# A change to a kernel

A Trainium2 kernel in Tile. Each change is traced through the code before it is run; then its result is given, and at the end why.

## The inputs

From the reference program:

~~~python
D_MODEL = 1024
BATCH = 1
SEQ = 1024
DEPTH = 2
GRID_W = 64
CHUNK = 128
Q_BLOCK = 128
D_A = D_MODEL // 2
H_A = 8
HD_A = D_A // H_A
D_B = D_MODEL // 2
HEAD_DIM = 64
H_B = D_B // HEAD_DIM
KV_HEADS = 2
Q_PER_KV = H_B // KV_HEADS
D_KV = KV_HEADS * HEAD_DIM
ROPE_AXIS_DIM = HEAD_DIM // 2
ROPE_THETA = 10000.0
EPS = 1e-6
SPLITS = (D_A, D_A, D_A, D_B, D_KV, D_KV, D_B)
D_IN = sum(SPLITS)
D_MIX = D_A + D_B
DEPTH_2 = 1
N_MIXERS = 4
NORM_EPS = 1e-6
GLA_HEADS = 4
GLA_DK = D_MODEL // 2
GLA_DV = D_MODEL
GLA_RANK = 16
GLA_TAU = 16.0
GLA_CHUNK = 64
GLA_IN = 2 * GLA_DK + 2 * GLA_DV + GLA_RANK
RWKV_HEAD = 64
RWKV_HEADS = D_MODEL // RWKV_HEAD
RWKV_DECAY_RANK = 64
RWKV_A_RANK = 64
RWKV_GATE_RANK = 128
RWKV_GN_EPS = 64e-5
RWKV_SHIFT_MIXES = 6
SB_HEADS = 16
SB_HEAD_DIM = D_MODEL // SB_HEADS
SB_BLOCK = 128
ML_HEADS = 4
ML_DK = D_MODEL // 2
ML_DV = D_MODEL
ML_CHUNK = 64
ML_IN = 2 * ML_DK + 2 * ML_DV + 2 * ML_HEADS
FFN_DIM = 2816
CONV_WIDTH = 3
def setup_inputs(seed=0):
    out = dict(first_inputs(seed))
    for name, value in second_inputs(seed + 1).items():
        if name != "x":
            out[name + "_2"] = value
    return out
def setup_inputs(seed=0):
    import zlib
    import numpy as np
    out = dict(_drawn_inputs(seed))
    spreads = {}
    factors = {'ln_a_b': 2.915,
     'q_norm_g': 8.0,
     'k_norm_g': 8.0,
     'l0_norm1_2': 3.939,
     'l0_gla_b_alpha_2': 3.648,
     'l0_gla_out_norm_2': 8.0,
     'l0_norm2_2': 6.1,
     'l0_ffn_conv_b_2': 6.28,
     'final_norm_2': 2.891}
    for name, (base, spread) in spreads.items():
        noise = np.random.default_rng([zlib.crc32(name.encode()), seed]).standard_normal(out[name].shape)
        drawn = base * np.exp(spread * noise) if base else spread * noise
        out[name] = jnp.asarray(drawn.astype(out[name].dtype))
    for name, factor in factors.items():
        out[name] = (out[name] * factor).astype(out[name].dtype)
    return out
~~~

## The kernel

This version passes the check below.

~~~python
from contextlib import ExitStack
import numpy as np
import concourse.bass as bass
import concourse.tile as tile
from concourse import mybir
F32 = mybir.dt.float32
F32R = mybir.dt.float32r
U32 = mybir.dt.uint32
AF = mybir.ActivationFunctionType
ALU = mybir.AluOpType
AX = mybir.AxisListType
PSUM = bass.MemoryType.PSUM
DRAM = bass.MemoryType.DRAM
EPS = 1e-6
NT = 8
KT = 8
FT = 22
N_WARM = 20
ALPHA, SB = 3, 1
FG, DEC = 3, 0
W5 = (87, 88, 91, 92, 93)
def build(tc, a):
    nc = tc.nc
    seq = [0]
    def T(pool, shape, tag, dt=F32, bufs=None):
        seq[0] += 1
        return pool.tile(shape, dt, tag=tag, name=f"{tag}_{seq[0]}", bufs=bufs)
    def opened(stack, name, side="left"):
        return stack.enter_context(tc.tile_pool(name=name, bufs=1, side=side, reuse_waits="tile"))
    def opened_psum(stack, name):
        return stack.enter_context(tc.tile_pool(name=name, bufs=1, space=PSUM, reuse_waits="tile"))
    def tt(out, in0, in1, op, eng=None):
        (eng or nc.vector).tensor_tensor(out=out, in0=in0, in1=in1, op=op)
    def stt(out, in0, scalar, in1, op0, op1):
        nc.vector.scalar_tensor_tensor(out=out, in0=in0, scalar=scalar, in1=in1, op0=op0, op1=op1)
    def mm(out, lhsT, rhs, start, stop):
        nc.tensor.matmul(out, lhsT, rhs, start=start, stop=stop)
    def act(out, in_, func, **kw):
        nc.scalar.activation(out=out, in_=in_, func=func, **kw)
    def load(out, in_):
        nc.sync.dma_start(out=out, in_=in_)
    def split(hi, lo, src, on_act=False):
        if on_act:
            nc.scalar.copy(hi, src)
        else:
            nc.vector.tensor_copy(hi, src)
        tt(lo, src, hi, ALU.subtract)
    top = ExitStack()
    top.enter_context(tc.manual_schedule(engines={mybir.EngineType.PE}))
    cst = opened(top, "cst")
    dram = top.enter_context(tc.tile_pool(name="dram", bufs=1, space=DRAM))
    ident = T(cst, [128, 128], "ident")
    load(ident, a["cst"][:, 0:128])
    identr = T(cst, [128, 128], "identr", F32R)
    nc.vector.tensor_copy(identr, ident)
    nhalf = T(cst, [128, 8], "nhalf")
    nc.vector.memset(nhalf, -0.5)
    def rstd_of(ss, n=1):
        v = T(cst, [128, n], f"ve{n}", bufs=4)
        nc.vector.tensor_scalar(out=v, in0=ss, scalar1=EPS, scalar2=None, op0=ALU.add)
        r = T(cst, [128, n], f"rs{n}", bufs=4)
        tt(r, v, nhalf[:, 0:n], ALU.pow, nc.gpsimd)
        return r
    def bcast(p, src, n, tag, bufs=1):
        t = T(p, [128, n], tag, bufs=bufs)
        load(t, src.broadcast_to([128, n]))
        return t
    xpool = opened(top, "xpool")
    def big(i, dt=F32R):
        return T(xpool, [128, 8192], f"X{i}", dt)
    def hT_half(i):
        return big(i).rearrange("p (s k t) -> p s k t", s=2, k=KT)
    class Weights:
        def __init__(self, names, p, p5, n5):
            self.p, self.p5, self.n5 = p, p5, n5
            self.chunks = [a[m][i] for m in names for i in range(a[m].shape[0])]
            self.done = []
            self.at = 0
        def get(self, n=1, ahead=4, on_act=False):
            i, self.at = self.at, self.at + n
            self.fill(ahead, on_act)
            return self.done[i:i + n]
        def fill(self, ahead, on_act=False):
            while len(self.done) < min(self.at + ahead, len(self.chunks)):
                i = len(self.done)
                raw = T(self.p, [128, 1024], "raw", bufs=2)
                load(raw, self.chunks[i])
                if i < 62 and (i - 62) % 8 > 2 or i in W5:
                    w = T(self.p5, [128, 2, 1024], "w5", F32R, bufs=5)
                else:
                    w = T(self.p, [128, 2, 1024], "w", F32R, bufs=3)
                split(w[:, 0], w[:, 1], raw, on_act)
                self.done.append(w)
    def to_T(src, dst, c0, ps_pool, n, k0=0):
        for j in range(0, n, 4):
            ps = T(ps_pool, [128, 4, 128], "tr", bufs=2)
            for k in range(4):
                nc.tensor.transpose(ps[:, k], src[:, (j + k) * 128:(j + k + 1) * 128], ident)
            split(dst[:, 0, k0 + j:k0 + j + 4, c0:c0 + 128],
                  dst[:, 1, k0 + j:k0 + j + 4, c0:c0 + 128], ps, on_act=True)
    def norm_scale(xt, xn, g, junk=None):
        ss = T(cst, [128, 1], "ss", bufs=4)
        act(xn if junk is None else junk, xt, AF.Square, scale=1.0 / 32, accum_out=ss)
        r = rstd_of(ss)
        stt(xn, xt, r, g, ALU.mult, ALU.mult)
    def steps3(ps, L, R, ks, first, last):
        for k in ks:
            mm(ps, L(k, 0), R(k, 0), k == first, False)
            mm(ps, L(k, 0), R(k, 1), False, False)
            mm(ps, L(k, 1), R(k, 0), False, k == last)
    def mm3(ps, L, R, n):
        steps3(ps, L, R, range(n), 0, n - 1)
    def stat(hT, t):
        h, c = hT[t // 4], (t % 4) * 128
        return lambda k, s: h[:, s, k, c:c + 128]
    def wcols(ws, ncol):
        per = 1024 // ncol
        v = [w.rearrange("p s (k c) -> p s k c", c=ncol) for w in ws]
        return lambda k, s: v[k // per][:, s, k % per, :]
    def tok(src, t):
        return src[t * 128:(t + 1) * 128, :]
    class Norms:
        def __init__(self, src, g, tile=None, ps_pool=None, ahead=2):
            self.src, self.g, self.tile, self.ps, self.ahead = src, g, tile, ps_pool, ahead
            self.raw, self.ready, self.at, self.hT = [], [], 0, []
        def fetch(self, xt=None):
            xt = self.tile("xt") if xt is None else xt
            load(xt, tok(self.src, len(self.raw)))
            self.raw.append(xt)
        def start(self, xn=None, junk=None):
            t = len(self.ready)
            if t < NT:
                if t == len(self.raw):
                    self.fetch()
                xn = self.tile("xn") if xn is None else xn
                norm_scale(self.raw[t], xn, self.g, junk)
                self.ready.append(xn)
        def turn(self, j):
            if self.at % 4 == 0 and j == 0:
                self.hT.append(hT_half(self.at // 4))
            t = self.at
            to_T(self.ready[t][:, 512 * j:], self.hT[t // 4], (t % 4) * 128, self.ps, 4, 4 * j)
            self.at += j
        def next(self):
            if self.at == NT:
                return
            while len(self.ready) < min(NT, self.at + self.ahead):
                self.start()
            self.turn(0)
            self.turn(1)
            self.start()
    x_cur = a["x"]
    sW = ExitStack()
    pW = opened(top, "pW")
    W = Weights(["w_in0", "w_out0", "w_in1", "w_out1", "gla_w_in", "gla_w_out", "w_up", "w_down"],
                pW, opened(sW, "pW5"), 94)
    g_pre = T(cst, [128, 1024], "gpre")
    norms = Norms(x_cur, g_pre)
    for l in range(2):
        sP = ExitStack()
        psL = opened_psum(sP, f"psA{l}")
        def tr(dt=F32):
            return T(psL, [128, 4, 128], "tr", dt, bufs=2)
        x_new = T(dram, [1024, 1024], f"x{l}")
        q_d = T(dram, [1024, 512], f"q{l}")
        y_d = T(dram, [1024, 512], f"y{l}")
        gb_d = T(dram, [512, 1024], f"gb{l}")
        sE = ExitStack()
        pE = opened(sE, f"pE{l}", "right")
        vn = [T(pE, [128, NT, 512], f"vn{s}", F32R) for s in range(2)]
        sN = ExitStack()
        pN = opened(sN, f"pN{l}", "right")
        norms.tile, norms.ps = lambda tag: T(pN, [128, 1024], tag, bufs=2), psL
        if l == 0:
            norms.fetch()
            load(g_pre, a["pre_g"][0:1, :].broadcast_to([128, 1024]))
            warm = tr()
            for _ in range(N_WARM):
                mm(warm[:, 0], ident, ident, True, True)
            norms.start()
            ws = W.get(4, 0, True)
            norms.start()
            norms.next()
        else:
            norms.start()
            norms.start()
            ws = W.get(4)
        hT = norms.hT
        lng = bcast(pE, a["ln_a_g"][l:l + 1, :], 512, "lng")
        lnb = bcast(pE, a["ln_a_b"][l:l + 1, :], 512, "lnb")
        sb = T(pE, [128, 8], "sb")
        load(sb, a["sb"][l])
        def token_block(ws, ncol, use, after=None, mid=None):
            for t in range(NT):
                ps = T(psL, [128, 512], "mm", bufs=6)[:, 0:ncol]
                for ks in (range(0, 4), range(4, KT)):
                    steps3(ps, stat(hT, t), wcols(ws, ncol), ks, 0, KT - 1)
                    if mid is not None and ks[0] == 0:
                        mid(t)
                use(t, ps)
                if after is not None:
                    after(t)
        def use_v(t, ps):
            st = T(pE, [128, 6], "bn", bufs=2)
            nc.vector.bn_stats(out=st, in_=ps)
            mv = T(pE, [128, 2], "mv", bufs=2)
            nc.vector.bn_aggr(out=mv, in_=st)
            r = rstd_of(mv[:, 1:2])
            v1 = T(pE, [128, 512], "t1", bufs=4)
            stt(v1, ps, mv[:, 0:1], lng, ALU.subtract, ALU.mult)
            stt(v1, v1, r, lnb, ALU.mult, ALU.add)
            split(vn[0][:, t], vn[1][:, t], v1, on_act=True)
        token_block(ws, 512, use_v, lambda t: t >= l and norms.next(), lambda t: l == t == 0 and norms.next())
        sN.close()
        sY = ExitStack()
        pY = opened(sY, f"pY{l}", "right")
        yA = T(pY, [128, NT, 512], "yA")
        wsT = W.get()[0]
        def spatial(h):
            ps = T(psL, [128, 512], "mm", bufs=6)
            mm3(ps, lambda k, s: wsT[:, s, h * 128:h * 128 + 128],
                lambda k, s: vn[s][:, :, h * 64:h * 64 + 64], 1)
            act(yA[:, :, h * 64:h * 64 + 64], ps.rearrange("p (c d) -> p c d", d=64),
                AF.Identity, bias=sb[:, h:h + 1])
        late = []
        def use_g(t, ps):
            th = T(pE, [128, 512], "t1", bufs=4)
            act(th, ps, AF.Tanh, scale=0.5)
            stt(th, th, 1.0, ps, ALU.add, ALU.mult)
            late.append((t, th))
            if t >= 2:
                while late:
                    i, x = late.pop(0)
                    stt(yA[:, i], x, 0.5, yA[:, i], ALU.mult, ALU.mult)
        def after_g(t):
            if t == 1:
                for h in range(8):
                    spatial(h)
        token_block(W.get(4), 512, use_g, after_g)
        def use_u(t, ps):
            tt(yA[:, t], ps, yA[:, t], ALU.mult)
            load(tok(y_d, t), yA[:, t])
        token_block(W.get(4), 512, use_u)
        sY.close()
        sE.close()
        sR = ExitStack()
        pR = opened(sR, f"pR{l}")
        Kst = T(pR, [128, 2, 2, 1024], "K", F32R)
        V = T(pR, [128, NT, 2, 192], "V", F32R)
        sT_ = ExitStack()
        pT = opened(sT_, f"pT{l}", "right")
        cs = T(cst, [128, 1024], "gpost").rearrange("p (j t d) -> p j t d", j=2, t=NT)
        load(cs, a["rope"])
        tab = T(pT, [128, 2, 2, NT, 64], "tab")
        for i, nm, sc in ((1, "k_norm_g", 1.0), (0, "q_norm_g", 0.125)):
            g = bcast(pT, a[nm][l:l + 1, :], 64, "g64")
            gsw = T(pT, [128, 64], "gsw")
            gv, sv = (x.rearrange("p (b u i) -> p b u i", u=2, i=16) for x in (g, gsw))
            for u in range(2):
                nc.vector.tensor_copy(sv[:, :, u], gv[:, :, 1 - u])
            for j, x in enumerate((g, gsw)):
                stt(tab[:, i, j], cs[:, j], sc, x.unsqueeze(1).broadcast_to([128, NT, 64]), ALU.mult, ALU.mult)
        def rope(dst, ps, n, i, t):
            sq = T(pT, [128, n * 64], f"sq{n}", bufs=n // 4 or 1)
            act(sq, ps, AF.Square, scale=0.125)
            hv = lambda x: x.rearrange("p (h d) -> p h d", d=64)
            s = T(pT, [128, n], f"s{n}", bufs=2)
            nc.vector.tensor_reduce(out=s, in_=hv(sq), axis=AX.X, op=ALU.add)
            r = rstd_of(s, n)
            qn = T(pT, [128, n * 64], f"qn{n}", bufs=2)
            tt(hv(qn), hv(ps), r.unsqueeze(2).broadcast_to([128, n, 64]), ALU.mult)
            tt(hv(dst), hv(qn), tab[:, i, 0, t].unsqueeze(1).broadcast_to([128, n, 64]), ALU.mult)
            w4 = lambda x: x.rearrange("p (h b u i) -> p h b u i", b=2, u=2, i=16)
            st4 = tab[:, i, 1, t].rearrange("p (b u i) -> p b u i", u=2, i=16)
            for u in range(2):
                tt(w4(sq)[:, :, :, u, :], w4(qn)[:, :, :, 1 - u, :],
                   st4[:, :, u, :].unsqueeze(1).broadcast_to([128, n, 2, 16]), ALU.mult, nc.gpsimd)
            tt(dst, dst, sq, ALU.add)
        kds = {}
        def use_kv(t, ps):
            vv = ps[:, 128:256].rearrange("p (v d) -> p v d", d=64)
            nc.scalar.copy(V[:, t, :, 0:64], vv)
            tt(V[:, t, :, 64:128], vv, V[:, t, :, 0:64], ALU.subtract)
            nc.scalar.copy(V[:, t, :, 128:192], V[:, t, :, 0:64])
            kr = T(pT, [128, 128], "kr")
            rope(kr, ps[:, 0:128], 2, 1, t)
            kd = kds[t] = T(pT, [128, 2, 128], "kd", F32R, bufs=3)
            split(kd[:, 0], kd[:, 1], kr)
        def turn_k(t):
            kd = kds.pop(t)
            pk = tr(F32R)[:, 0:2]
            for s in range(2):
                nc.tensor.transpose(pk[:, s], kd[:, s], identr)
            for v in range(2):
                for e in range(2):
                    nc.scalar.copy(Kst[64 * e:64 * e + 64, :, v, t * 128:t * 128 + 128], pk[64 * v:64 * v + 64])
        token_block(W.get(2), 256, use_kv, lambda t: turn_k(t - 2) if t >= 2 else None)
        qTs, qss = {}, {}
        def use_q(t, ps):
            qr = T(pT, [128, 512], "t1", bufs=2)
            rope(qr, ps, 8, 0, t)
            if t == 0:
                qss[0] = T(pT, [128, 8, 2, 64], "qs", F32R)
                split_q(0, qr)
            else:
                load(tok(q_d, t), qr)
        def split_q(qt, q):
            split(qss[qt][:, :, 0], qss[qt][:, :, 1], q.rearrange("p (h d) -> p h d", d=64))
        def prep_turn(g):
            qt, kv = divmod(g, 2)
            qT = qTs[g] = T(pR, [128, 4, 128], "qT", F32R, bufs=2)
            pq = tr(F32R)
            for k in range(4):
                nc.tensor.transpose(pq[:, k], qss[qt][:, 4 * kv + k].rearrange("p s d -> p (s d)"), identr)
            nc.scalar.copy(qT, pq)
        token_block(W.get(4), 512, use_q, lambda t: kds and turn_k(min(kds)))
        ws = W.get(4)
        def gate_b(u, ps, th):
            hf, j = 1 - u // 4, u % 4
            for k in range(0, KT, 2):
                steps3(ps, wcols(ws[j:j + 1], 128), lambda k, s: hT[hf][:, s, k, :], range(k, k + 2), 0, KT - 1)
                if k < KT - 2:
                    yield
            act(th, ps, AF.Tanh, scale=0.5)
            stt(th, th, 1.0, ps, ALU.add, ALU.mult)
            load(gb_d[j * 128:(j + 1) * 128, hf * 512:hf * 512 + 512], th)
            yield
        for u in range(6):
            for _ in gate_b(u, T(psL, [128, 512], "mm", bufs=6), T(pT, [128, 512], "t1", bufs=2)):
                pass
            if u in (1, 2):
                prep_turn(u - 1)
        sT_.close()
        sP.close()
        sB = ExitStack()
        psL = opened_psum(sB, f"psB{l}")
        pB = opened(sB, f"pB{l}", "right")
        pQ = opened(sB, f"pQ{l}", "right")
        g_post = bcast(cst, a["post_g"][l:l + 1, :], 1024, "gpost")
        g_pre = bcast(cst, a["pre_g"][1:2, :] if l == 0 else a["norm1"], 1024, "gpre")
        XB = big(1, F32).rearrange("p (u k) -> p u k", u=8)
        qf, ya = XB[:, 7, 0:512], XB[:, 7, 512:1024]
        count = [0, 0]
        Ps, gbs, pos, yTs = {}, {}, {}, {}
        def prep_load(qt):
            gbs[qt] = T(pB, [128, 4, 128], "gb", bufs=2)
            for j in (0, 2):
                load(gbs[qt][:, j:j + 2], gb_d[128 * j:128 * j + 256, qt * 128:qt * 128 + 128]
                     .rearrange("(j p) t -> p j t", p=128))
            if qt:
                load(qf, tok(q_d, qt))
                qss[qt] = T(pQ, [128, 8, 2, 64], "qs", F32R)
                split_q(qt, qf)
        def scores(g):
            qt, kv = divmod(g, 2)
            sm = T(pQ, [128, 4], "sm", bufs=3)
            P = {}
            for hh in (0, 2, 1, 3):
                ps = T(psL, [128, 1024], "S", bufs=2)
                for c in range(2):
                    for s in range(2):
                        mm(ps[:, 512 * c:512 * c + 512], qTs[g][:, hh],
                           Kst[:, s, kv, 512 * c:512 * c + 512], s == 0, s == 1)
                    if c == 0:
                        yield
                nm = T(pQ, [128, 1], "nm", bufs=4)
                nc.vector.reduce_max(out=nm, in_=ps, axis=AX.X, negate=True)
                P[hh] = XB[:, count[1] % 7]
                count[1] += 1
                act(P[hh], ps, AF.Exp, bias=nm, accum_out=sm[:, hh:hh + 1])
                if hh == 3:
                    ri = T(pQ, [128, 4], "ri", bufs=3)
                    nc.vector.reciprocal(ri, sm)
                    rb = T(pQ, [128, 4, 64], "rb")
                    nc.vector.tensor_copy(rb, ri.unsqueeze(2).broadcast_to([128, 4, 64]))
                    Ps[g] = P, rb
                yield
        def turn(g, u):
            qt, kv = divmod(g, 2)
            P, rb = Ps[g]
            pr, k2 = divmod(u, 4)
            ptr = tr().rearrange("p (k e) t -> p k e t", k=2)
            for k in range(2):
                for e in range(2):
                    kt = 2 * k2 + k
                    nc.tensor.transpose(ptr[:, k, e], P[pr + 2 * e][:, kt * 128:kt * 128 + 128], ident)
            PT = XA[:, count[0] % 8]
            count[0] += 1
            split(PT[:, 0], PT[:, 1], ptr, on_act=True)
            return PT
        def gate(g):
            qt, kv = divmod(g, 2)
            rb = Ps[g][1]
            pr_ = tr()[:, 0:2]
            for j in range(2):
                nc.tensor.transpose(pr_[:, j], rb[:, 2 * j:2 * j + 2].rearrange("p h d -> p (h d)"), ident)
            gr = gbs[qt][:, 2 * kv:2 * kv + 2]
            stt(gr, gr, 0.5, pr_, ALU.mult, ALU.mult)
        def attend(g, u, PT):
            qt, kv = divmod(g, 2)
            pr, k2 = divmod(u, 4)
            if k2 == 0:
                pos[pr] = T(psL, [128, 512], "po", bufs=1)[:, 0:256]
            po = pos[pr]
            for k in range(2):
                kt = 2 * k2 + k
                for s in range(2):
                    mm(po, V[:, kt, kv, pr * 64:pr * 64 + 128], PT[:, s, k].rearrange("p h t -> p (h t)"),
                       kt == 0 and s == 0, kt == 7 and s == 1)
            if k2 == 3:
                mine, other = slice(64 * pr, 64 * pr + 64), slice(64 - 64 * pr, 128 - 64 * pr)
                ol = T(pB, [128, 256], "ol")
                nc.scalar.copy(ol[mine], po[other])
                tt(ol[mine], po[mine], ol[mine], ALU.add)
                gr = gbs[qt][mine, 2 * kv:2 * kv + 2]
                tt(gr, ol[mine].rearrange("p (j t) -> p j t", j=2), gr, ALU.mult)
                if kv == 1 and pr == 1:
                    yb = yTs[qt, 1] = T(pB, [128, 2, 4, 128], "yb", F32R)
                    split(yb[:, 0], yb[:, 1], gbs.pop(qt), on_act=True)
        def turn_ya(qt):
            load(ya, tok(y_d, qt))
            yTs[qt, 0] = T(pB, [128, 2, 4, 128], "ya", F32R)
            to_T(ya, yTs[qt, 0], 0, psL, 4)
        def project(qt):
            xt = T(pB, [128, 1024], "xt")
            load(xt, tok(x_cur, qt))
            tmp = T(pB, [128, 1024], "tmp")
            ss = T(cst, [128, 2], "ss2", bufs=2)
            for c in range(2):
                ps = T(psL, [128, 512], "o", bufs=1)
                for k in range(KT):
                    steps3(ps, lambda k, s: yTs[qt, k // 4][:, s, k % 4, :], wcols(wo[4 * c:4 * c + 4], 512),
                           [k], 0, KT - 1)
                    if k < KT - 1:
                        yield
                sl = slice(512 * c, 512 * c + 512)
                act(tmp[:, sl], ps, AF.Square, scale=1.0 / 32, accum_out=ss[:, c:c + 1])
                tt(tmp[:, sl], ps, g_post[:, sl], ALU.mult)
                if c == 1:
                    s = T(cst, [128, 1], "ss", bufs=4)
                    tt(s, ss[:, 0:1], ss[:, 1:2], ALU.add)
                    r = rstd_of(s)
                    stt(xt, tmp, r, xt, ALU.mult, ALU.add)
                    load(tok(x_new, qt), xt)
                yield
        wo = W.get(8, 0)
        units = [gate_b(6, T(psL, [128, 512], "o", bufs=1), T(pB, [128, 1024], "xt")[:, 0:512]),
                 gate_b(7, T(psL, [128, 512], "po", bufs=1), T(pB, [128, 1024], "tmp")[:, 0:512])]
        for i, _ in enumerate(scores(0)):
            next(units[i // 4])
        XA = big(0).rearrange("p (u s k h t) -> p u s k h t", u=8, s=2, k=2, h=2)
        prep_load(0)
        norms = Norms(x_new, g_pre, ps_pool=psL)
        lag, queue, stepped = [], [], [None]
        def step(*ks):
            if queue and stepped[0] != (g, u) and queue[0][1] % 8 in ks:
                next(queue[0][0])
                stepped[0] = g, u
                queue[0][1] += 1
                if queue[0][1] == 16:
                    queue.pop(0)
        for g in range(2 * NT):
            qt, kv = divmod(g, 2)
            nxt = scores(g + 1) if g + 1 < 2 * NT else iter(())
            if kv == 0 and qt + 1 < NT:
                prep_load(qt + 1)
            if g == 2 * NT - 1:
                W.fill(FG, True)
            for u in range(8):
                if kv == 0 and u == 2 and qt > 0:
                    queue.append([project(qt - 1), 0])
                PT = turn(g, u)
                next(nxt, None)
                if u == 2:
                    gate(g)
                if u == 5 and g + 2 < 2 * NT:
                    prep_turn(g + 2)
                step(1, 2, 3, 4, 5, 6, 7)
                if kv == 1 and u == 7:
                    turn_ya(qt)
                lag.append((g, u, PT))
                if len(lag) > 3:
                    attend(*lag.pop(0))
                step(0)
                if g == 2 * NT - 1 and u in (1, 3, 5):
                    i = u // 2 + 1
                    norms.fetch(XB[:, i])
                    norms.start(XB[:, i], XB[:, 3 if i < 3 else 4])
        queue.append([project(NT - 1), 0])
        while lag:
            attend(*lag.pop(0))
        for p, n in queue:
            for i in range(n, 16):
                if p is queue[-1][0]:
                    for j in {0: (0, 1, 0), 2: (1,), 4: (0,), 6: (1,)}.get(i, ()):
                        norms.turn(j)
                next(p)
        sB.close()
        sR.close()
        x_cur = x_new
    x_new = T(dram, [1024, 1024], "xg")
    y_d = T(dram, [1024, 1024], "yg")
    sH = ExitStack()
    pY = opened(sH, "pY", "right")
    yTs = {0: [T(pY, [128, 2, 4, 128], f"yT{j}", F32R) for j in range(2)]}
    sG = ExitStack()
    pG = opened(sG, "pG", "right")
    pG4 = opened(sG, "pG4", "right")
    psG = opened_psum(sG, "psG")
    aT = T(pG, [128, 1024], "aT", F32R)
    wup = T(pG, [128, 512], "wup", F32R)
    mask = T(pG, [128, 128], "mask")
    load(mask, a["cst"][:, 128:256])
    cols = T(pG, [128, 3], "cols")
    load(cols, a["cst"][:, 256:259])
    fresh = T(pG, [128, 512], "fresh")
    nc.gpsimd.memset(fresh, 1.0)
    nc.gpsimd.memset(fresh.rearrange("p (c i) -> p c i", i=64)[:, :, 0:1], 0.0)
    was = T(pG, [128, 8, 128], "kk", F32R)
    def f4(dt=F32):
        return T(pG4, [128, NT, 128], "f4", dt, bufs=5)
    def pair():
        return T(W.p5, [128, 2, 1024], "w5", F32R, bufs=5)
    def f3(ps, L, R, start=True, stop=True):
        mm(ps, L[0], R[0], start, False)
        mm(ps, L[0], R[1], False, False)
        mm(ps, L[1], R[0], False, stop)
    norms.tile, norms.ps = lambda tag: f4().rearrange("p t i -> p (t i)"), psG
    norms.start()
    norms.start()
    on = bcast(cst, a["gla_out_norm"], 1024, "gpost")
    def gmm(n=512):
        return T(psG, [128, 512], "mm", bufs=2)[:, 0:n]
    def split_alpha():
        wal = f4()
        load(wal, a["w_alpha_down"])
        nc.vector.tensor_copy(was, wal)
        w4, r4 = (x.rearrange("p k (b u i) -> p k b u i", u=2, i=16) for x in (was, wal))
        tt(w4[:, :, :, 1], r4[:, :, :, 1], w4[:, :, :, 0], ALU.subtract)
        wu = f4().rearrange("p t i -> p (t i)")[:, 0:512]
        load(wu, a["w_alpha_up"])
        nc.vector.tensor_copy(wup, wu)
        nc.vector.tensor_scalar(out=wu, in0=wu, scalar1=cols[:, 0:1], scalar2=None, op0=ALU.mult)
        stt(wup, wup, cols[:, 1:2], wu, ALU.mult, ALU.add)
    def alpha_low():
        for hf in range(2):
            ps = gmm()
            for k in range(KT):
                for s in range(2):
                    mm(ps, was[:, k], hT[hf][:, s, k, :], k == 0 and s == 0, k == KT - 1 and s == 1)
            sl = aT[:, hf * 512:hf * 512 + 512]
            act(sl, ps, AF.Identity, bias=cols[:, 2:3])
            tt(sl[64:96], ps[64:96], sl[64:96], ALU.subtract)
    ch = lambda x: x.rearrange("p t (c i) -> p t c i", c=2)
    def decays(h):
        z = T(psG, [128, NT, 128], "big")
        flat = lambda x: x.rearrange("p t i -> p (t i)")
        bl = T(pG, [128, NT, 1], "bl")
        bs, ep, en = f4(), f4(), f4()
        parts = [slice(4 * hf, 4 * hf + 4) for hf in range(2)]
        for hf, ts_ in enumerate(parts):
            mm(flat(z[:, ts_]), wup[:, h * 128:h * 128 + 128], aT[:, hf * 512:hf * 512 + 512], True, True)
        for ts_ in parts:
            b = bs[:, ts_]
            act(b, z[:, ts_], AF.Abs)
            act(b, b, AF.Exp, scale=-1.0)
            act(b, b, AF.Ln, bias=1.0)
            stt(b, z[:, ts_], 0.0, b, ALU.min, ALU.subtract)
            nc.vector.tensor_tensor_scan(flat(b), fresh, flat(b), 0.0, ALU.mult, ALU.add)
            nc.vector.tensor_copy(bl[:, ts_], b[:, :, 63:64])
            tt(b[:, :, 0:64], b[:, :, 0:64], bl[:, ts_].broadcast_to([128, 4, 64]), ALU.subtract)
        for ts_ in parts:
            act(en[:, ts_], bs[:, ts_], AF.Exp, scale=-1.0 / 16)
            act(ep[:, ts_], bs[:, ts_], AF.Exp, scale=1.0 / 16)
        act(bl, bl, AF.Exp, scale=1.0 / 16)
        gd = T(pG, [128, NT - 1, 1], "gd")
        tt(gd, bl[:, 1:NT], ep[:, 0:NT - 1, 127:128], ALU.mult)
        return ep, en, gd
    def chunks(h, v, rs, kT, sT, qq, gd):
        S = Sp = None
        for t in range(NT):
            if t < NT - 1:
                pk = T(psG, [128, 512], "tr", bufs=2)[:, 0:256]
                f3(pk, kT(t), v(t))
            po = T(psG, [128, 512], "po", bufs=2)[:, 0:256]
            f3(po, sT(t), v(t), True, S is None)
            if S is not None:
                f3(po, qq(t), Sp, False, True)
            if t < NT - 1:
                Sn = T(pG, [128, 256], "S", bufs=2)
                if S is None:
                    nc.scalar.copy(Sn, pk)
                else:
                    stt(Sn, S, gd[:, t], pk, ALU.mult, ALU.add)
                S = Sn
                Sp = [T(pG, [128, 256], f"S{i}", F32R, bufs=SB) for i in range(2)]
                split(Sp[0], Sp[1], S, on_act=True)
            ss = T(cst, [128, 1], "ss", bufs=4)
            y = T(pG, [128, 256], "y", bufs=2)
            act(y, po, AF.Square, scale=1.0 / 16, accum_out=ss)
            r = rstd_of(ss)
            stt(y, po, r, on[:, h * 256:h * 256 + 256], ALU.mult, ALU.mult)
            stt(y, y, 0.5, rs[t], ALU.mult, ALU.mult)
            load(y_d[t * 128:t * 128 + 128, h * 256:h * 256 + 256], y)
            yield
    ws = W.get(2, 1)
    hT = norms.hT
    for h in range(4):
        if h:
            ws = W.get(2, 1)
        vs = [pair().rearrange("p s (t c) -> p s t c", t=4) for _ in range(2)]
        def of(x):
            return lambda t: [x[:, s, 128 * t:128 * t + 128] for s in range(2)]
        def v(t):
            return [vs[t // 4][:, s, t % 4] for s in range(2)]
        for t in range(NT):
            if h == 0 and t == 6:
                alpha_low()
            ps = gmm(256)
            for half in range(2):
                steps3(ps, stat(hT, t), wcols(ws, 256), range(4 * half, 4 * half + 4), 0, KT - 1)
                if half == 0 and (t == 6 if h == 0 else t == DEC):
                    dec = decays(h)
            split(*v(t), ps, on_act=True)
            if h == 0:
                if t:
                    norms.next()
                if t == ALPHA:
                    split_alpha()
        ep, en, gd = dec
        kk = T(pG, [128, NT, 128], "kk")
        ke = f4()
        ws = W.get(1, 2)
        for hf in range(2):
            ps = gmm().rearrange("p (t i) -> p t i", t=4)
            mm3(ps.rearrange("p t i -> p (t i)"), wcols(ws, 128), lambda k, s: hT[hf][:, s, k, :], KT)
            ts_ = slice(4 * hf, 4 * hf + 4)
            tt(kk[:, ts_], ps, en[:, ts_], ALU.mult)
            n = 4 - hf
            ts_ = slice(4 * hf, 4 * hf + n)
            tt(ke[:, ts_], kk[:, ts_], gd[:, ts_].broadcast_to([128, n, 128]), ALU.mult)
        qq = T(cst, [128, 1024], "gpre").rearrange("p (t i) -> p t i", t=NT)
        qp, kp = pair(), pair()
        halves = lambda x: x.rearrange("p s (t i) -> p s t i", t=NT)
        ws = W.get(1, 2)
        for hf in range(2):
            ps = gmm().rearrange("p (t i) -> p t i", t=4)
            mm3(ps.rearrange("p t i -> p (t i)"), wcols(ws, 128), lambda k, s: hT[hf][:, s, k, :], KT)
            ts_ = slice(4 * hf, 4 * hf + 4)
            stt(qq[:, ts_], ps, 128.0 ** -0.5, ep[:, ts_], ALU.mult, ALU.mult)
            split(halves(qp)[:, 0, ts_], halves(qp)[:, 1, ts_], qq[:, ts_], on_act=True)
            n = 4 - hf
            pt = T(psG, [128, 4, 128], "tr", bufs=2)[:, 0:n]
            for k in range(n):
                nc.tensor.transpose(pt[:, k], ke[:, 4 * hf + k], ident)
            ts_ = slice(4 * hf, 4 * hf + n)
            split(halves(kp)[:, 0, ts_], halves(kp)[:, 1, ts_], pt, on_act=True)
        rs = []
        sT = f4()
        nc.gpsimd.memset(sT, 0.0)
        sp = T(pG, [128, 2, 1024], "sp", F32R)
        run = chunks(h, v, rs, of(kp), of(sp), of(qp), gd)
        ws = W.get(2, 3 if h == 3 else 1)
        for t in range(NT):
            ps = gmm(256)
            for half in range(2):
                steps3(ps, stat(hT, t), wcols(ws, 256), range(4 * half, 4 * half + 4), 0, KT - 1)
                if half == 0 and t >= 6:
                    next(run)
            r_ = T(pG, [128, 256], "rs", bufs=3)
            rs.append(r_)
            act(r_, ps, AF.Tanh, scale=0.5)
            stt(r_, r_, 1.0, ps, ALU.add, ALU.mult)
            if t == 0:
                sc = T(psG, [128, NT, 128], "big")
                for i in range(NT):
                    mm(sc[:, i], kk[:, i], qq[:, i], True, True)
                nc.vector.copy_predicated(sT, mask.bitcast(U32).unsqueeze(1).broadcast_to([128, NT, 128]), sc)
                split(halves(sp)[:, 0], halves(sp)[:, 1], sT, on_act=True)
            elif t > 1:
                next(run)
            if h == 3 and t == 4:
                y0 = f4().rearrange("p t i -> p (t i)")
                load(y0, tok(y_d, 0))
            elif h == 3 and t > 5:
                to_T(y0[:, 512 * (t - 6):], yTs[0][t - 6], 0, psG, 4)
    sG.close()
    pH = opened(sH, "pH", "right")
    psH = opened_psum(sH, "psH")
    g_pre = bcast(cst, a["norm2"], 1024, "gpre")
    hT = [hT_half(0), hT_half(1)]
    wo = W.get(8, 0)
    def turn_y(t):
        y = yrs.pop(t)
        yTs[t] = [T(pH, [128, 2, 4, 128], f"yT{j}", F32R, bufs=2) for j in range(2)]
        for j in range(2):
            to_T(y[:, 512 * j:], yTs[t][j], 0, psH, 4)
            yield
    def turn_x(t):
        xn = T(pH, [128, 1024], "xn", bufs=3)
        norm_scale(xts.pop(t), xn, g_pre)
        for j in (0, 4):
            to_T(xn[:, 128 * j:], hT[t // 4], (t % 4) * 128, psH, 4, j)
            yield
    xts, yrs = {}, {}
    for t in range(NT):
        for i in range(max(t, 1), min(t + 2, NT - 1) + 1):
            if i not in yTs and i not in yrs:
                yrs[i] = T(pH, [128, 1024], "yr", bufs=2)
                nc.scalar.dma_start(out=yrs[i], in_=tok(y_d, i))
        ty = turn_y(t + 1) if t + 1 < NT else iter(())
        tx = turn_x(t - 1) if t else iter(())
        xt = xts[t] = T(pH, [128, 1024], "xt", bufs=3)
        load(xt, tok(x_cur, t))
        for c in range(2):
            ps = T(psH, [128, 512], "mm", bufs=4)
            for half in range(2):
                steps3(ps, lambda k, s: yTs[t][k // 4][:, s, k % 4, :], wcols(wo[4 * c:4 * c + 4], 512),
                       range(4 * half, 4 * half + 4), 0, KT - 1)
                for step in ((), (tx,), (ty, tx), (ty,))[2 * c + half]:
                    next(step, None)
            sl = slice(512 * c, 512 * c + 512)
            tt(xt[:, sl], xt[:, sl], ps, ALU.add)
            if t == NT - 1 and c == 0:
                W.fill(3)
        load(tok(x_new, t), xt)
    xn = T(cst, [128, 1024], "gpost")
    norm_scale(xts[NT - 1], xn, g_pre)
    sH.close()
    sW.close()
    x_cur = x_new
    sF = ExitStack()
    pF = opened(sF, "pF", "right")
    gs = T(pF, [128, FT, 1024], "gs")
    cw = T(pF, [128, 2 * FT, 3], "cw")
    load(cw, a["conv_w"])
    cb = T(pF, [128, 2 * FT], "cb")
    load(cb, a["conv_b"])
    sU = ExitStack()
    pU = opened(sU, "pU", "right")
    psU = opened_psum(sU, "psU")
    cv = {}
    def up_mm(ps, w, hf):
        mm3(ps[:, 512 * hf:512 * hf + 512], w, lambda k, s: hT[hf][:, s, k, :], KT)
    def up_use(n, ps):
        i, g = divmod(n, 2)
        j = i + FT * g
        c = cv[g] = T(pU, [128, 1024], f"c{g}")
        act(c, ps, AF.Identity, scale=cw[:, j, 2:3], bias=cb[:, j:j + 1])
        stt(c[:, 1:], ps[:, :1023], cw[:, j, 1:2], c[:, 1:], ALU.mult, ALU.add)
        stt(c[:, 2:], ps[:, :1022], cw[:, j, 0:1], c[:, 2:], ALU.mult, ALU.add)
        if g == 1:
            th = T(pU, [128, 1024], "th")
            act(th, cv[0], AF.Tanh, scale=0.5)
            stt(th, th, 1.0, cv[0], ALU.add, ALU.mult)
            stt(gs[:, i], th, 0.5, cv[1], ALU.mult, ALU.mult)
    def gsplit(n):
        gT = gX[:, n % 4]
        split(gT[:, 0], gT[:, 1], gs[:, n % FT])
        return gT
    first = [(wcols(W.get(1, 2), 128), T(psU, [128, 1024], "u", bufs=3)) for _ in range(3)]
    for hf in range(2):
        for n, (w, ps) in enumerate(first):
            up_mm(ps, w, hf)
            if hf == 0 and n == 1:
                to_T(xn, hT[1], 384, psU, KT)
            if hf == 1:
                up_use(n, ps)
    for n in range(3, 2 * FT):
        w = wcols(W.get(1, 2), 128)
        ps = T(psU, [128, 1024], "u", bufs=3)
        up_mm(ps, w, 0)
        if n == 2 * FT - 1:
            gX = big(0).rearrange("p (u s k) -> p u s k", u=4, s=2)
            gTs = [gsplit(k) for k in range(2)]
        up_mm(ps, w, 1)
        up_use(n, ps)
    sU.close()
    sD = ExitStack()
    pD = opened(sD, "pD", "right")
    psD = opened_psum(sD, "psD")
    acc = big(1, F32).rearrange("p (t c) -> p t c", t=NT)
    load(acc, x_cur.rearrange("(t p) c -> p t c", p=128))
    gf = bcast(cst, a["final_norm"], 1024, "gpre")
    n = 0
    last = 4
    ssd = T(pD, [128, 2, NT], "ssd")
    def finish(t):
        ss = T(cst, [128, 1], "ss", bufs=4)
        tt(ss, ssd[:, 0, t:t + 1], ssd[:, 1, t:t + 1], ALU.add)
        r = rstd_of(ss)
        stt(acc[:, t], acc[:, t], r, gf, ALU.mult, ALU.mult)
        load(tok(a["out"], t), acc[:, t])
    for c in range(2):
        ps = [T(psD, [128, 512], "d", bufs=8) for t in range(NT)]
        gT, ww = {}, {}
        def down(t, ks):
            steps3(ps[t], lambda k, s: gT[k][:, s, t * 128:t * 128 + 128], lambda k, s: ww[k][:, s], ks, 0, FT - 1)
        for kt in range(0, FT, 2):
            w = W.get(1, 2, True)[0].rearrange("p s (k c) -> p s k c", k=2)
            for k in range(2):
                ww[kt + k] = w[:, :, k]
                gT[kt + k] = gTs.pop(0) if gTs else gsplit(n)
                n += 1
            if c == 0 or kt < FT - last:
                for t in (6, 7, 4, 5, 0, 1, 2, 3):
                    down(t, range(kt, kt + 2))
        if c == 1:
            tail = ExitStack()
            tail.enter_context(tc.manual_schedule(engines={mybir.EngineType.DVE, mybir.EngineType.Activation}))
        for t in range(NT):
            if c == 1:
                down(t, range(FT - last, FT))
            sl = acc[:, t, 512 * c:512 * c + 512]
            tt(sl, sl, ps[t], ALU.add)
            act(T(pD, [128, 512], "sq", bufs=2), sl, AF.Square, scale=1.0 / 32, accum_out=ssd[:, c, t:t + 1])
            if c == 1 and t:
                finish(t - 1)
    finish(NT - 1)
    tail.close()
    sD.close()
    sF.close()
    top.close()
def _rope_tables():
    inv = np.float32(10000.0) ** (-np.arange(0, 32, 2, dtype=np.float32) / np.float32(32))
    s = np.arange(1024)
    row, col = (s // 64).astype(np.float32), (s % 64).astype(np.float32)
    ar, ac = row[:, None] * inv[None, :], col[:, None] * inv[None, :]
    cos = np.concatenate([np.cos(ar), np.cos(ar), np.cos(ac), np.cos(ac)], 1)
    sin = np.concatenate([-np.sin(ar), np.sin(ar), -np.sin(ac), np.sin(ac)], 1)
    t = np.stack([cos, sin]).astype(np.float32).reshape(2, 8, 128, 64)
    return np.ascontiguousarray(t.transpose(2, 0, 1, 3))
def _constants():
    i = np.arange(128)
    low = (i == 33) | (i >= 96)
    cols = np.stack([low, 1 - 2 * low, (i >= 32) & (i < 64)], 1)
    return np.concatenate([np.eye(128), i[:, None] <= i[None, :], cols], 1).astype(np.float32)
def _cols(w, n):
    k, c = w.shape[0] // 128, w.shape[1] // n
    per = 1024 // n
    return w.reshape(k // per, per, 128, c, n).transpose(3, 0, 2, 1, 4).reshape(c * (k // per), 128, 1024)
def pack(inputs):
    f = {k: np.asarray(v) for k, v in inputs.items()
         if not k.startswith(("l1_", "l2_", "l3_"))}
    d = {"x": f["x"][0], "cst": _constants(), "rope": _rope_tables()}
    for n in ("pre_g", "post_g", "ln_a_g", "ln_a_b", "q_norm_g", "k_norm_g"):
        d[n] = f[n]
    d["sb"] = f["spatial_b"].transpose(0, 2, 1)
    for l in range(2):
        w = f["w_in"][l]
        u, v, g, q, k, vv, gb = np.split(w, [512, 1024, 1536, 2048, 2176, 2304], axis=1)
        ws = f["spatial_w"][l].transpose(2, 0, 1).reshape(1, 128, 1024)
        d[f"w_in{l}"] = np.concatenate([_cols(v, 512), ws, _cols(g, 512), _cols(u, 512),
                                        _cols(w[:, 2048:2304], 256), _cols(q, 512), _cols(gb, 128)])
        d[f"w_out{l}"] = _cols(f["w_out"][l], 512)
    w = f["l0_gla_w_in_2"]
    parts = []
    for h in range(4):
        parts += [_cols(w[:, 1024 + 256 * h:1280 + 256 * h], 256), _cols(w[:, 512 + 128 * h:640 + 128 * h], 128),
                  _cols(w[:, 128 * h:128 * h + 128], 128), _cols(w[:, 2048 + 256 * h:2304 + 256 * h], 256)]
    d["gla_w_in"] = np.concatenate(parts)
    down = w[:, 3072:3088].reshape(8, 128, 16).transpose(1, 0, 2)
    no = np.zeros((128, 8, 32), np.float32)
    d["w_alpha_down"] = np.concatenate([down, down, no, down, down, down, down], 2)
    up, bias = f["l0_gla_w_alpha_up_2"], f["l0_gla_b_alpha_2"][None]
    d["w_alpha_up"] = np.concatenate([up, up, bias, bias, np.zeros((30, 512), np.float32), up, up, up, up])
    d["gla_out_norm"] = f["l0_gla_out_norm_2"][None]
    d["gla_w_out"] = _cols(f["l0_gla_w_out_2"], 512)
    d["norm1"], d["norm2"] = f["l0_norm1_2"][None], f["l0_norm2_2"][None]
    up = f["l0_ffn_w_up_2"]
    c = _cols(up, 128)
    d["w_up"] = np.stack([c[:FT], c[FT:]], 1).reshape(2 * FT, 128, 1024)
    d["conv_w"] = f["l0_ffn_conv_w_2"].reshape(3, 2 * FT, 128).transpose(2, 1, 0)
    d["conv_b"] = f["l0_ffn_conv_b_2"].reshape(2 * FT, 128).transpose(1, 0)
    d["w_down"] = _cols(f["l0_ffn_w_down_2"], 512)
    d["final_norm"] = f["final_norm_2"][None]
    return {k: np.ascontiguousarray(v) for k, v in d.items()}
def kernel(**inputs):
    import concourse.bacc as _bacc
    from concourse.bass_utils import run_bass_kernel_spmd as _run
    nc = _bacc.Bacc("TRN2", target_bir_lowering=False, num_devices=1)
    arrays = pack(inputs)
    aps = {k: nc.dram_tensor(k, v.shape, mybir.dt.from_np(v.dtype), kind="ExternalInput").ap()
           for k, v in arrays.items()}
    aps["out"] = nc.dram_tensor("out", (1024, 1024), F32, kind="ExternalOutput").ap()
    with tile.TileContext(nc) as tc:
        build(tc, aps)
    r = _run(nc, [arrays], core_ids=[0])
    return r.results[0]["out"][None]
~~~

## The check

Each version is built for the chip and then run in the instruction-level simulator with its race detector on. The run must end, and the outputs must be finite and agree with the reference within bounds. A version can fail by a data race, a semaphore race, a deadlock, NaN or inf, wrong values, a read of memory that it has not written, or a refusal by the build. The simulator fills memory that was never written with NaN and refuses most reads of bytes that still belong to an earlier tile. Tile gives a tile its slot at its first write; tiles of one tag take their slots in the order in which the code first writes them, while other ready work may be reordered; a deadlock over slots is found when the kernel is built.

## Change 1, to the kernel above

~~~diff
--- before.py
+++ after.py
@@ -16,8 +16,11 @@
 KT = 8
 FT = 22
 N_WARM = 20
-ALPHA, SB = 3, 1
-FG, DEC = 3, 0
+ALPHA, SB = 4, 1
+FG, DEC = 2, 0
+HP = 30
+MIDS = (4,)
+OWN = (91,)
 W5 = (87, 88, 91, 92, 93)
 def build(tc, a):
     nc = tc.nc
@@ -83,7 +86,10 @@
         def fill(self, ahead, on_act=False):
             while len(self.done) < min(self.at + ahead, len(self.chunks)):
                 i = len(self.done)
-                raw = T(self.p, [128, 1024], "raw", bufs=2)
+                if i in OWN:
+                    raw = T(self.own, [128, 1024], "raw2")
+                else:
+                    raw = T(self.p, [128, 1024], "raw", bufs=2)
                 load(raw, self.chunks[i])
                 if i < 62 and (i - 62) % 8 > 2 or i in W5:
                     w = T(self.p5, [128, 2, 1024], "w5", F32R, bufs=5)
@@ -502,6 +508,7 @@
     y_d = T(dram, [1024, 1024], "yg")
     sH = ExitStack()
     pY = opened(sH, "pY", "right")
+    W.own = pY
     yTs = {0: [T(pY, [128, 2, 4, 128], f"yT{j}", F32R) for j in range(2)]}
     sG = ExitStack()
     pG = opened(sG, "pG", "right")
@@ -529,8 +536,8 @@
     norms.start()
     norms.start()
     on = bcast(cst, a["gla_out_norm"], 1024, "gpost")
-    def gmm(n=512):
-        return T(psG, [128, 512], "mm", bufs=2)[:, 0:n]
+    def gmm(n=512, tag="mm"):
+        return T(psG, [128, 512], tag, bufs=2)[:, 0:n]
     def split_alpha():
         wal = f4()
         load(wal, a["w_alpha_down"])
@@ -560,17 +567,17 @@
         parts = [slice(4 * hf, 4 * hf + 4) for hf in range(2)]
         for hf, ts_ in enumerate(parts):
             mm(flat(z[:, ts_]), wup[:, h * 128:h * 128 + 128], aT[:, hf * 512:hf * 512 + 512], True, True)
+        act(bs, z, AF.Abs)
+        act(bs, bs, AF.Exp, scale=-1.0)
+        act(bs, bs, AF.Ln, bias=1.0)
         for ts_ in parts:
             b = bs[:, ts_]
-            act(b, z[:, ts_], AF.Abs)
-            act(b, b, AF.Exp, scale=-1.0)
-            act(b, b, AF.Ln, bias=1.0)
             stt(b, z[:, ts_], 0.0, b, ALU.min, ALU.subtract)
             nc.vector.tensor_tensor_scan(flat(b), fresh, flat(b), 0.0, ALU.mult, ALU.add)
             nc.vector.tensor_copy(bl[:, ts_], b[:, :, 63:64])
             tt(b[:, :, 0:64], b[:, :, 0:64], bl[:, ts_].broadcast_to([128, 4, 64]), ALU.subtract)
+            act(en[:, ts_], b, AF.Exp, scale=-1.0 / 16)
         for ts_ in parts:
-            act(en[:, ts_], bs[:, ts_], AF.Exp, scale=-1.0 / 16)
             act(ep[:, ts_], bs[:, ts_], AF.Exp, scale=1.0 / 16)
         act(bl, bl, AF.Exp, scale=1.0 / 16)
         gd = T(pG, [128, NT - 1, 1], "gd")
@@ -587,14 +594,15 @@
             if S is not None:
                 f3(po, qq(t), Sp, False, True)
             if t < NT - 1:
-                Sn = T(pG, [128, 256], "S", bufs=2)
-                if S is None:
-                    nc.scalar.copy(Sn, pk)
-                else:
-                    stt(Sn, S, gd[:, t], pk, ALU.mult, ALU.add)
-                S = Sn
-                Sp = [T(pG, [128, 256], f"S{i}", F32R, bufs=SB) for i in range(2)]
-                split(Sp[0], Sp[1], S, on_act=True)
+                with tc.high_priority(HP):
+                    Sn = T(pG, [128, 256], "S", bufs=2)
+                    if S is None:
+                        nc.scalar.copy(Sn, pk)
+                    else:
+                        stt(Sn, S, gd[:, t], pk, ALU.mult, ALU.add)
+                    S = Sn
+                    Sp = [T(pG, [128, 256], f"S{i}", F32R, bufs=SB) for i in range(2)]
+                    split(Sp[0], Sp[1], S, on_act=True)
             ss = T(cst, [128, 1], "ss", bufs=4)
             y = T(pG, [128, 256], "y", bufs=2)
             act(y, po, AF.Square, scale=1.0 / 16, accum_out=ss)
@@ -616,7 +624,7 @@
         for t in range(NT):
             if h == 0 and t == 6:
                 alpha_low()
-            ps = gmm(256)
+            ps = gmm(256, ("mm", "po")[t % 2])
             for half in range(2):
                 steps3(ps, stat(hT, t), wcols(ws, 256), range(4 * half, 4 * half + 4), 0, KT - 1)
                 if half == 0 and (t == 6 if h == 0 else t == DEC):
@@ -639,6 +647,16 @@
             n = 4 - hf
             ts_ = slice(4 * hf, 4 * hf + n)
             tt(ke[:, ts_], kk[:, ts_], gd[:, ts_].broadcast_to([128, n, 128]), ALU.mult)
+        sT = f4()
+        nc.gpsimd.memset(sT, 0.0)
+        sp = T(pG, [128, 2, 1024], "sp", F32R)
+        sc = T(psG, [128, NT, 128], "big")
+        def score(hf):
+            ts_ = slice(4 * hf, 4 * hf + 4)
+            for i in range(4 * hf, 4 * hf + 4):
+                mm(sc[:, i], kk[:, i], qq[:, i], True, True)
+            nc.vector.copy_predicated(sT[:, ts_], mask.bitcast(U32).unsqueeze(1).broadcast_to([128, 4, 128]), sc[:, ts_])
+            split(halves(sp)[:, 0, ts_], halves(sp)[:, 1, ts_], sT[:, ts_], on_act=True)
         qq = T(cst, [128, 1024], "gpre").rearrange("p (t i) -> p t i", t=NT)
         qp, kp = pair(), pair()
         halves = lambda x: x.rearrange("p s (t i) -> p s t i", t=NT)
@@ -647,6 +665,8 @@
             ps = gmm().rearrange("p (t i) -> p t i", t=4)
             mm3(ps.rearrange("p t i -> p (t i)"), wcols(ws, 128), lambda k, s: hT[hf][:, s, k, :], KT)
             ts_ = slice(4 * hf, 4 * hf + 4)
+            if hf == 1:
+                score(0)
             stt(qq[:, ts_], ps, 128.0 ** -0.5, ep[:, ts_], ALU.mult, ALU.mult)
             split(halves(qp)[:, 0, ts_], halves(qp)[:, 1, ts_], qq[:, ts_], on_act=True)
             n = 4 - hf
@@ -656,28 +676,22 @@
             ts_ = slice(4 * hf, 4 * hf + n)
             split(halves(kp)[:, 0, ts_], halves(kp)[:, 1, ts_], pt, on_act=True)
         rs = []
-        sT = f4()
-        nc.gpsimd.memset(sT, 0.0)
-        sp = T(pG, [128, 2, 1024], "sp", F32R)
         run = chunks(h, v, rs, of(kp), of(sp), of(qp), gd)
         ws = W.get(2, 3 if h == 3 else 1)
         for t in range(NT):
             ps = gmm(256)
             for half in range(2):
                 steps3(ps, stat(hT, t), wcols(ws, 256), range(4 * half, 4 * half + 4), 0, KT - 1)
-                if half == 0 and t >= 6:
-                    next(run)
+                if half == 0:
+                    if t == 0:
+                        score(1)
+                    elif t in MIDS:
+                        next(run)
             r_ = T(pG, [128, 256], "rs", bufs=3)
             rs.append(r_)
             act(r_, ps, AF.Tanh, scale=0.5)
             stt(r_, r_, 1.0, ps, ALU.add, ALU.mult)
-            if t == 0:
-                sc = T(psG, [128, NT, 128], "big")
-                for i in range(NT):
-                    mm(sc[:, i], kk[:, i], qq[:, i], True, True)
-                nc.vector.copy_predicated(sT, mask.bitcast(U32).unsqueeze(1).broadcast_to([128, NT, 128]), sc)
-                split(halves(sp)[:, 0], halves(sp)[:, 1], sT, on_act=True)
-            elif t > 1:
+            if t >= NT - 7 + len(MIDS) - 1:
                 next(run)
             if h == 3 and t == 4:
                 y0 = f4().rearrange("p t i -> p (t i)")
~~~

### Trace

1. The diff, hunk by hunk.
- Constants: `ALPHA` 3 to 4, `FG` 3 to 2; new `HP`, `MIDS`, `OWN`.
- `fill`: chunk 91 gets its raw tile from `self.own`, tag `raw2`.
- `W.own = pY`.
- `gmm` takes a tag.
- `decays`: Abs, Exp and Ln run over all of `bs`; the `en` Exp moves into the first loop.
- `chunks`: the S update and its split go under `tc.high_priority(HP)`.
- v loop: `ps` alternates between tags `mm` and `po`.
- `sT`, `sp` and `sc` are made before the q loop; `score(hf)` replaces the single block at t == 0.
- r loop: `score(1)` in the middle of t = 0; the `next(run)` calls are rearranged.

2. Which chunk is 91, and is `W.own` set by then? `w_in` has 4+1+4+4+2+4+4 = 23 chunks and `w_out` 8, so two layers end at 62. GLA input has 6 per head, 62 to 85. `gla_w_out` is 86 to 93, `w_up` starts at 94. With `at` = 86, the last head's `W.get(2, 3)` fills only to 88. Chunk 91 comes in `wo = W.get(8, 0)`, long after `W.own = pY`. `sH` still holds pY open there. `raw2` is used once, so one buffer suffices.

3. Does pY's extra 4096 bytes fit? In bytes per partition:
- cst: `ident` and `identr` 1024, `nhalf` 32, `ve`/`rs` for n = 1, 2, 8 at 128 each 768, `ss` 128, `ss2` 64, `gpre` and `gpost` 8192; 10208 in all.
- xpool 65536, pW 8192+24576, pW5 40960. Running total 149472.
- pY: 8192+4096 = 12288, giving 161760.
- pG: aT 4096, wup 2048, mask 512, cols 32, fresh 2048, kk 4096, bl 32, gd 32, S 2048, S0 and S1 2048, y 2048, rs 3072, sp 8192; 30304, giving 192064.
- pG4: 20480, giving 212544.
The Trainium skill's SBUF page gives about 208 KiB usable, so a few hundred bytes remain. A cross-check: the rope phase of the passing kernel totals 149472 + pR 32768 + pT 30336 = 212576, which is more. The later pH phase is 149472+12288+49152 = 210912. Space closes.

4. PSUM in psG: `tr` 2, `mm` 2, `po` 2, `big` 2 banks, 8 in all. No tag is new and the shape stays [128, 512]. In the v loop t = 0, 2, 4, 6 take `mm` and t = 1, 3, 5, 7 take `po`. Could a `po` slot be held by something that waits on the v loop? At h = 1, t = 1, the slot comes from chunk 6 of head 0, whose last reader is `stt(y, po, r, ...)`; it needs `rstd_of` and `on`, nothing from head 1. In turn chunk 0 of a head waits for v's `split`, which reads only `ps`. At h = 0, t = 6, `alpha_low` takes two `mm` tiles, each freed by its act and tt before `ps` needs one. No cycle.

5. `ALPHA` = 4. Three tokens were turned at the end of layer 1, tokens 3 and 4 are started before the head loop. `norms.next` at t = 1 to 5 turns tokens 3 to 7 and starts 5, 6, 7 at t = 1, 2, 3. At t = 4 it turns 6, starts nothing, and `split_alpha` writes `wal` and `wu`. The v product at t = 7 needs token 7, turned at t = 5. `f4` at that point holds at most token 7's tiles plus `xn` 6, out of 5 slots. `was` and `wup` exist before `alpha_low` at t = 6.

6. `FG` = 2: the early fill covers 62 and 63, which head 0's first two weights need; `W.get(2, 1)` then fills to 64. The `w` tag has three buffers, held by w_out1's 54, 55, 56 until `project(7)`, and that does not depend on the later fills. Fewer early fills ask for fewer slots.

7. `decays`. `act(bs, z, AF.Abs)` reads [128, 8, 128] fp32, two adjacent banks, and both `z` matmuls precede it. The skill's ScalarE page allows 4K of free dimension in PSUM. Exp and Ln follow in place. Does `en` read the finished `b`? `act(en[:, ts_], b, ...)` stands after `tt(b[:, :, 0:64], ..., ALU.subtract)`, and nothing later writes `b`. `bl` is copied before the subtraction, as needed. The first writes of `f4` run `bs`, `en`, `ep`, then `ke`, then `sT`: five tiles. In the next head `bs` reuses a slot freed after `ep`, `en` one freed after `kk`, `ep` one freed after `qq`.

8. `score`. Names: `qq` and `halves` are bound after the `def` but before the first call at hf == 1; `kk`, `sT`, `sp`, `sc` stand before it. `ts_` and `hf` inside are local, so the q loop's `ts_` survives. At hf == 1 `score(0)` reads `qq[:, 0:4]`, written by the hf = 0 `stt`, and `kk[:, 0:4]`, written in the k loop. `score(1)` runs in the r loop, after the hf = 1 `stt` wrote `qq[:, 4:8]`. Each call fills exactly one bank (4 × 128 × 4 = 2048 bytes), so `copy_predicated` on bank one does not meet the PE's writes to bank two. Each product is start and stop at once, so a cleared zero region loses no sum. `sc`'s slot waits for `z`, whose readers are all in `decays`.

9. `sT` is zeroed whole on GpSimd, in SBUF, before either predicated copy; mask, output and data are all [128, 4, 128]. `sp` has one buffer: its first write in head h waits for head h−1's chunk products, which all precede on the PE. Both halves of `sp` are written before `chunks` first reads, at t = 1.

10. Does the generator run out or fall short? `chunks` yields 8 times. The trailing condition is `t >= 8 - 7 + 1 - 1` = 1, so t = 1 to 7 give seven calls, and t = 4's middle gives one. Order: t = 1 chunk 0, t = 2 chunk 1, t = 3 chunk 2, t = 4 middle chunk 3 and end chunk 4, then 5, 6, 7. Chunk 3 uses `rs[3]`, appended at t = 3; chunk 4 uses `rs[4]`, appended a few lines above. `rs` has three buffers: writing number 3 needs chunk 0's `y`, issued at t = 1; number 5 needs chunk 2's, issued at t = 3. The `y0` load at t = 4 follows chunk 0's store, at t = 1.

11. `high_priority(HP)`: its body holds no yield. With `SB` = 1, a new `S0` waits for `f3(po, qq(t), Sp, ...)`, which is earlier on the PE. Raised priority can only pick work that is already ready, and `S`, `S0`, `S1` are first written only inside the block. The signature is not in the printed lines; Tile's dependencies still order the data.

12. Weighing. No fault was met. The riskiest access is `sp`/`qq` being read in halves; `halves(sp)[:, 0, ts_]` in both `score` calls before t = 1's `next(run)` closes it. The changed GLA phase leaves a few hundred bytes of SBUF; its total is below what the rope phase already uses. What remains open is the builder's handling of `high_priority`. The forecast is a pass.

Verdict before the run: it passes the check (chance of passing: 88 in 100).

### Result

The version passed the check.

## Why change 1 passed

A near version produced NaN or inf:

~~~text
NonfiniteError: yg_1793_10598 has 131072 nan elements, 100%
~~~

From that version to this one:

~~~diff
--- before.py
+++ after.py
@@ -19,5 +19,7 @@
 ALPHA, SB = 4, 1
 FG, DEC = 2, 0
-HP, MID = 0, 7
+HP = 30
+MIDS = (4,)
+OWN = (91,)
 W5 = (87, 88, 91, 92, 93)
 def build(tc, a):
@@ -85,5 +87,8 @@
             while len(self.done) < min(self.at + ahead, len(self.chunks)):
                 i = len(self.done)
-                raw = T(self.p, [128, 1024], "raw", bufs=2)
+                if i in OWN:
+                    raw = T(self.own, [128, 1024], "raw2")
+                else:
+                    raw = T(self.p, [128, 1024], "raw", bufs=2)
                 load(raw, self.chunks[i])
                 if i < 62 and (i - 62) % 8 > 2 or i in W5:
@@ -504,4 +509,5 @@
     sH = ExitStack()
     pY = opened(sH, "pY", "right")
+    W.own = pY
     yTs = {0: [T(pY, [128, 2, 4, 128], f"yT{j}", F32R) for j in range(2)]}
     sG = ExitStack()
@@ -680,5 +686,5 @@
                     if t == 0:
                         score(1)
-                    elif t >= MID:
+                    elif t in MIDS:
                         next(run)
             r_ = T(pG, [128, 256], "rs", bufs=3)
@@ -686,5 +692,5 @@
             act(r_, ps, AF.Tanh, scale=0.5)
             stt(r_, r_, 1.0, ps, ALU.add, ALU.mult)
-            if t >= MID - 6 + 1:
+            if t >= NT - 7 + len(MIDS) - 1:
                 next(run)
             if h == 3 and t == 4:
~~~

The fragile place is the drive of `chunks`, a generator with one yield per token: its eighth chunk exists only if it is resumed eight times. The code decides this, by plain counting.

Here `elif t in MIDS` resumes it once, at t = 4. The trailing `if t >= NT - 7 + len(MIDS) - 1` is t >= 8 - 7 + 1 - 1 = 1, so t = 1 to 7 resume it seven times. That makes eight, and chunk 7 runs. Before the change, `t >= 6` gave two and `t > 1` gave six, also eight.

The near version had MID = 7. `elif t >= MID` fired once, and `t >= MID - 6 + 1`, that is t >= 2, six times: seven in all. No head ran chunk 7, so `load(y_d[t * 128:t * 128 + 128, ...], y)` for t = 7 was never issued, and rows 896 to 1023 of `yg` stayed unwritten. The simulator fills such memory with NaN. The later read of `tok(y_d, 7)` is 128 × 1024 = 131072 elements, exactly the message's count at 100%. The message does not name the reading instruction; that load into `yrs` is the likely one.

The resume bound in the new trailing condition is what cures it. `HP` and the separate raw tile change no call count.

On a chip. No chip run of this version is shown, and a pass in the simulator leaves that open.

The trace in hindsight. The forecast was right. Step 10 decided it: "seven calls, and t = 4's middle gives one" makes eight, the count that the near version missed by one. It also placed `rs[3]` and `rs[4]` before the chunks that read them.

Step 3's totals, 212544, 212576 and 210912 bytes, recount the same, as do step 2's chunk numbers and step 5's token counts.

Step 12 named the halves of `sp` and `qq` as the riskiest access; the near failure lay in the call count instead. Step 11 rested on an unprinted `high_priority`; the pass settles that this use builds and runs in the simulator. That the SBUF space closes is settled for the build too.

To carry over. When a change moves the `next` calls that drive a generator between loop positions, count the resumptions over the whole loop against its yields. A call short silently leaves out the last chunk's instructions, including its store.
